# A change to a kernel

A Trainium2 kernel in Tile for eight cores. Each change is traced through the code before it is run; then its result is given, and at the end why.

## The inputs

From the reference program:

~~~python
D_MODEL = 1024
BATCH = 1
SEQ = 256
DEPTH = 1
GRID_W = 64
D_MIX = D_MODEL
HEAD_DIM = 64
N_Q_HEADS = 8
N_KV_HEADS = 2
GQA_GROUP = N_Q_HEADS // N_KV_HEADS
ATTN_W = N_Q_HEADS * HEAD_DIM
KV_W = N_KV_HEADS * HEAD_DIM
LRU_W = D_MIX - ATTN_W
LRU_BLOCKS = 8
LRU_BW = LRU_W // LRU_BLOCKS
LRU_C = 8.0
CONV_W = 4
CONV_PAD_L = 2
ROPE_THETA = 10000.0
ROPE_HALF = HEAD_DIM // 2
Q_BLOCK = 128
N_EXPERTS = 32
TOP_K = 4
D_FF = D_MODEL
SWIGLU_ALPHA = 1.702
SWIGLU_LIMIT = 7.0
MOE_BLOCK = 256
NORM_EPS = 1e-5
IN_W = ATTN_W + 2 * KV_W + 2 * LRU_W
kernel_name = 'hybrid_attn_rglru_moe_encoder'
_drawn_inputs = setup_float32
def setup_float32(seed: int = 0) -> dict:
    key = jax.random.key(0)
    ks = jax.random.split(key, 32)
    f32 = jnp.float32
    L = DEPTH
    def nrm(k, shape, fan_in):
        return jax.random.normal(k, shape, f32) * (fan_in ** -0.5)
    def gain(k, shape):
        return 1.0 + 0.05 * jax.random.normal(k, shape, f32)
    def bias(k, shape, s=0.01):
        return s * jax.random.normal(k, shape, f32)
    u = jax.random.uniform(ks[10], (L, 2, LRU_W), f32, minval=0.9, maxval=0.999)
    sgm = u ** (1.0 / LRU_C)
    lru_lam = jnp.log(sgm) - jnp.log1p(-sgm)
    return {
        'x': jax.random.normal(ks[0], (BATCH, SEQ, D_MODEL), f32),
        'norm1_g': gain(ks[1], (L, D_MODEL)),
        'w_in': nrm(ks[2], (L, D_MODEL, IN_W), D_MODEL),
        'q_norm_g': gain(ks[3], (L, HEAD_DIM)),
        'k_norm_g': gain(ks[4], (L, HEAD_DIM)),
        'conv_w': nrm(ks[5], (L, CONV_W, LRU_W), CONV_W),
        'conv_b': bias(ks[6], (L, LRU_W)),
        'lru_wa': nrm(ks[7], (L, 2, LRU_BLOCKS, LRU_BW, LRU_BW), LRU_BW),
        'lru_ba': bias(ks[8], (L, 2, LRU_W), 0.1),
        'lru_wi': nrm(ks[9], (L, 2, LRU_BLOCKS, LRU_BW, LRU_BW), LRU_BW),
        'lru_bi': bias(ks[11], (L, 2, LRU_W), 0.1),
        'lru_lam': lru_lam,
        'attn_out_g': gain(ks[12], (L, ATTN_W)),
        'lru_out_g': gain(ks[13], (L, LRU_W)),
        'w_out': nrm(ks[14], (L, D_MIX, D_MODEL), D_MIX),
        'norm2_g': gain(ks[15], (L, D_MODEL)),
        'w_router': nrm(ks[16], (L, D_MODEL, N_EXPERTS), D_MODEL),
        'b_router': bias(ks[17], (L, N_EXPERTS)),
        'w_gate': nrm(ks[18], (L, N_EXPERTS, D_MODEL, D_FF), D_MODEL),
        'b_gate': bias(ks[19], (L, N_EXPERTS, D_FF)),
        'w_up': nrm(ks[20], (L, N_EXPERTS, D_MODEL, D_FF), D_MODEL),
        'b_up': bias(ks[21], (L, N_EXPERTS, D_FF)),
        'w_down': nrm(ks[22], (L, N_EXPERTS, D_FF, D_MODEL), D_FF),
        'b_down': bias(ks[23], (L, N_EXPERTS, D_MODEL)),
        'final_g': gain(ks[24], (D_MODEL,)),
    }
def setup_float32(seed=0):
    import zlib
    import numpy as np
    out = dict(_drawn_inputs(seed))
    spreads = {}
    factors = {'b_gate': 8.0, 'b_up': 23.963, 'b_down': 8.0}
    for name, (base, spread) in spreads.items():
        noise = np.random.default_rng([zlib.crc32(name.encode()), seed]).standard_normal(out[name].shape)
        drawn = base * np.exp(spread * noise) if base else spread * noise
        out[name] = __import__('jax').numpy.asarray(drawn.astype(out[name].dtype))
    for name, factor in factors.items():
        out[name] = (out[name] * factor).astype(out[name].dtype)
    return out
def setup_inputs():
    return {k: jnp.asarray(v).astype(jnp.bfloat16) for k, v in setup_float32(0).items()}
~~~

## The kernel

This version passes the check below. Parts that the changes do not touch are left out, as marked.

~~~python
import math
import numpy as np
import ml_dtypes
import concourse.bass as bass
from concourse import mybir
BF = mybir.dt.bfloat16
FH = mybir.dt.float16
F32 = mybir.dt.float32
ALU = mybir.AluOpType
ACT = mybir.ActivationFunctionType
AX = mybir.AxisListType
GROUPS = [list(range(8))]
CAP = 128
RING = 50
OUTST = 4
def input_shard_spec():
    c = ("core_a", "core_b", "hbm")
    return {
        "conv_w": (None, None, c),
        "conv_b": (None, c),
        "lru_wa": (None, None, c, None, None),
        "lru_wi": (None, None, c, None, None),
# ... lines 23 to 36 left out
def _consts():
# ... lines 38 to 43 left out
    cs = np.concatenate([np.cos(ang), np.sin(ang)], 1).astype(np.float32)
    p = np.arange(128)
    rot = np.zeros((128, 128))
    for m in range(128):
        if m % 32 < 16:
            rot[m + 16, m] = -1.0
        else:
            rot[m - 16, m] = 1.0
    blk64 = (p[:, None] // 64 == p[None, :] // 64) * 1.0
    b4 = (p[:, None] % 64 // 2 == p[None, :] % 64 // 2) * 1.0
# ... lines 54 to 60 left out
    cb = np.concatenate([rot, blk64, sel2, utri, iota1, b4, ind], 1).astype(bf)
    return np.eye(128).astype(bf), cs, cb
def kernel(tc, ins, outs):
    nc = tc.nc
    out = outs[0]
    id_np, cs_np, cb_np = _consts()
    id_d = nc.inline_tensor(id_np, name="const_ident")
    cs_d = nc.inline_tensor(cs_np, name="const_rope")
    cb_d = nc.inline_tensor(cb_np, name="const_tab")
    pid = nc.partition_id()
    kvh = pid // 4
    V, S, G, T = nc.vector, nc.scalar, nc.gpsimd, nc.tensor
    EACT = mybir.EngineType.Activation
    def rsqrt(dst, src, scale, bias, post=0.0):
        S.activation(dst, src, ACT.Ln, scale=scale, bias=bias)
        S.activation(dst, dst, ACT.Exp, scale=-0.5, bias=post)
    with tc.sbuf_pool(name="const", bufs=1) as cp, tc.sbuf_pool(name="wring", bufs=RING) as wp, \
            tc.sbuf_pool(name="work", bufs=1) as sp:
        sync, act, pool = nc.sync, nc.scalar, nc.gpsimd
        eps = cp.tile([128, 4], F32, name="eps")
        V.memset(eps[:, 0:1], 1e-5)
        V.memset(eps[:, 1:2], 1e-30)
        V.memset(eps[0:64, 2:3], math.log(0.125))
        V.memset(eps[64:128, 2:3], 0.0)
        V.memset(eps[:, 3:4], 1e-6)
        mhalf = cp.tile([128, 1], F32, name="mhalf")
        V.memset(mhalf[:], -0.5)
        ones = cp.tile([128, 128], BF, name="ones")
        V.memset(ones[:], 1.0)
        xn = sp.tile([128, 2, 1024], BF, name="xn")
        win = sp.tile([128, 8, 384], BF, name="win")
        wsrc = ins["w_in"][0].rearrange("(k p) n -> p k n", p=128)
        def load_win(o, base, idx):
# ... lines 94 to 111 stand in the diff
        sel2 = cb[:, 256:258]
        utri, iota1, b4 = [cb[:, 258 + i * 128:386 + i * 128] for i in range(3)]
        ind5 = cb[:, 642:1154]
        Ra = sp.tile([8, 128], BF, name="Ra")
        Rb = sp.tile([3, 128], BF, name="Rb")
        g2r = sp.tile([8, 128], BF, name="g2r")
        pool.dma_start(out=Ra[0:4, 0:64], in_=ins["conv_w"][0])
# ... lines 119 to 128 stand in the diff
        wo = sp.tile([128, 8, 128], BF, name="wo")
        for h in range(2):
            sync.dma_start(out=wo[64 * (1 - h):64 * (1 - h) + 64, :, :],
                           in_=ins["w_out"][0, 512 * h:512 * h + 512, :].rearrange("(r p) n -> p r n", p=64))
        xs = sp.tile([128, 2, 128], BF, name="xs")
        sync.dma_start(out=xs[:], in_=ins["x"][0].rearrange("(p c) n -> p c n", c=2)[:, :, bass.ds(pid * 128, 128)])
        wrb = sp.tile([128, 32], BF, name="wrb")
        sync.dma_start(out=wrb[:], in_=ins["w_router"][0])
        brb = sp.tile([128, 32], BF, name="brb")
        sync.dma_start(out=brb[:], in_=ins["b_router"][0, :].partition_broadcast(128))
        sync.dma_start(out=g2r[:], in_=ins["norm2_g"][0, :].rearrange("(k p) -> k p", p=128))
        gfb = sp.tile([128, 256], BF, name="gfb")
        bgu = sp.tile([128, 4, 2, 2, 128], BF, name="bgu")
        V.memset(bgu[:], 0.0)
        V.memset(bgu[0:5, :, 1, :, :], 1.0)
        bdn = sp.tile([4, 1024], BF, name="bdn")
        wt = {}
        hist = []
        def load_small(dst, src):
            return lambda: sync.dma_start(out=dst, in_=src)
        fg = ins["final_g"]
        small = [load_small(bdn[:], ins["b_down"][0])]
        for i, kk in enumerate(("b_gate", "b_up")):
            for hf in range(2):
                small.append(load_small(bgu[0:4, :, i, hf, :], ins[kk][0].rearrange("e (h j f) -> h j e f", h=2, j=4)[hf]))
        for hf in range(2):
            small.append(load_small(gfb[hf * 64:hf * 64 + 64, :],
                                    bass.AP(fg.tensor if isinstance(fg, bass.AP) else fg, hf * 512,
                                            [[0, 32], [256, 2], [1, 256]])))
        def load_w(dst, src, outst=OUTST):
            d = sync.dma_start(out=dst, in_=src)
            if len(hist) >= outst:
                tc.add_manual_dep(d.ins, hist[-outst].ins.name,
                                  mybir.DependencyInfo(mybir.DependencyClass.Sync, mybir.DependencyReason.DATA))
            hist.append(d)
        order = [(0, "w_gate"), (0, "w_up")]
        for e in range(1, 4):
            order += [(e, "w_gate"), (e - 1, "w_down"), (e, "w_up")]
        order.append((3, "w_down"))
        for e, k in order:
            if True:
                for j in range(8):
                    w = wp.tile([128, 1024], BF, name="wt", tag="wt")
                    wt[e, k, j] = w
                    if e < 3 or k != "w_down":
                        load_w(w[:], ins[k][0, e, 128 * j:128 * j + 128, :])
                        if len(hist) > 4 and small:
                            small.pop(0)()
        for hf in range(2):
            for j in range(8):
                load_w(wt[3, "w_down", j][:, hf * 512:hf * 512 + 512],
                       ins["w_down"][0, 3, 128 * j:128 * j + 128, hf * 512:hf * 512 + 512], 7)
        ev1f = sp.tile([128, 8, 132], F32, name="ev1f")
        ev1 = ev1f[:].bitcast(FH)
        ev2f = sp.tile([128, 8, 194], F32, name="ev2f")
        ev2 = ev2f[:].bitcast(BF)
        ev3 = sp.tile([128, 8, 256], BF, name="ev3")
        ev4 = sp.tile([128, 8, 256], BF, name="ev4")
        def xchg(dst, src, kind, stream=None):
            with tc.collective(replica_groups=GROUPS, shared_outs=[dst], sems=1, stream=stream or dst.name) as cc:
# ... lines 189 to 299 stand in the diff
            V.tensor_mul(qr[:], t2[lo, :], fac[lo, :])
            V.tensor_mul(kr[:], t2[hi, :], fac[hi, :])
            gt = q.tile([64, 256], F32, name="gt")
            V.tensor_copy(gt[:], hG[:])
            gx = q.tile([64, 256], F32, name="gx")
# ... lines 305 to 397 stand in the diff
                tc.sbuf_pool(name="rt", bufs=1) as rt:
            B = {}
            for tag in ("gu00", "gu01", "gu10", "gu11", "m1", "m0", "y0", "y1"):
                B[tag] = pp.tile([128, 512], F32, name=tag, tag=tag)
                V.memset(B[tag][:], 0.0)
            def b4d(tag):
                return B[tag][:].rearrange("p (a b) -> p a b", a=4)
            def bbf(tag):
                return B[tag][:].bitcast(BF)
            lgs = rt.tile([128, 66], F32, name="lgs")
            V.tensor_reduce(lgs[:], ev2f[:, :, 128:194].rearrange("p r f -> p f r"), AX.X, ALU.add)
            r2 = rt.tile([128, 2], F32, name="r2")
            rsqrt(r2[:], lgs[:, 64:66], 1.0 / 1024, eps[:, 0:1])
            lg = rt.tile([128, 2, 32], F32, name="lg")
            m8 = rt.tile([128, 2, 8], F32, name="m8")
            nmx = rt.tile([128, 2], F32, name="nmx")
            ex = rt.tile([128, 2, 32], F32, name="ex")
            em = rt.tile([128, 2, 32], F32, name="em")
            sme = rt.tile([128, 2], F32, name="sme")
            gts = rt.tile([128, 2, 4], F32, name="gts")
            mk = rt.tile([128, 2, 4], BF, name="mk")
            for c in range(2):
                V.scalar_tensor_tensor(lg[:, c, :], lgs[:, 32 * c:32 * c + 32], r2[:, c:c + 1], brb[:], ALU.mult, ALU.add)
                V.max(m8[:, c, :], lg[:, c, :])
                V.tensor_scalar(mk[:, c, :], lg[:, c, bass.ds(pid * 4, 4)], m8[:, c, 3:4], None, ALU.is_ge)
            pos = B["m0"][:, 0:8].rearrange("p (c e) -> p c e", c=2)
            T.matmul(pos[:, 0, :], utri, mk[:, 0, :], start=True, stop=True)
            T.matmul(pos[:, 1, :], utri, mk[:, 1, :], start=True, stop=False)
            T.matmul(pos[:, 1, :], ones[:], mk[:, 0, :], start=False, stop=True)
            cntp = B["m1"][0:1, 0:4]
            for c in range(2):
                T.matmul(cntp, ones[:, 0:1], mk[:, c, :], start=(c == 0), stop=(c == 1))
            cnt = rt.tile([1, 4], mybir.dt.int32, name="cnt")
            V.tensor_scalar(cnt[:], cntp, 1.0, float(CAP), ALU.max, ALU.min)
            pm = rt.tile([128, 2, 4], F32, name="pm")
            V.scalar_tensor_tensor(pm[:], pos, 1.0, mk[:], ALU.add, ALU.mult)
            Pm = rt.tile([128, 4, 2, CAP], BF, name="Pm")
            for e in range(4):
                for c in range(2):
                    V.tensor_scalar(Pm[:, e, c, :], iota1, pm[:, c, e:e + 1], r2[:, c:c + 1], ALU.is_equal, ALU.mult)
            V.tensor_scalar_mul(nmx[:], m8[:, :, 0], -1.0)
            for c in range(2):
                S.activation(ex[:, c, :], lg[:, c, :], ACT.Exp, bias=nmx[:, c:c + 1])
                V.scalar_tensor_tensor(em[:, c, :], lg[:, c, :], m8[:, c, 3:4], ex[:, c, :], ALU.is_ge, ALU.mult,
                                       accum_out=sme[:, c:c + 1])
            V.reciprocal(sme[:], sme[:])
            gb = rt.tile([128, 2, 4], BF, name="gb")
            for c in range(2):
                V.tensor_scalar_mul(gts[:, c, :], em[:, c, bass.ds(pid * 4, 4)], sme[:, c:c + 1])
            V.tensor_copy(gb[:], gts[:])
            Pg = rt.tile([128, 4, 2, CAP], BF, name="Pg")
            for e in range(4):
                for c in range(2):
                    G.tensor_scalar(Pg[:, e, c, :], iota1, pm[:, c, e:e + 1], gts[:, c, e:e + 1], ALU.is_equal, ALU.mult)
            gT = rt.tile([4, 2, 128], BF, name="gT")
            PgT = rt.tile([128, 4, 2, 128], BF, name="PgT")
            send = [rt.tile([128, 2, 512], BF, name=f"send{h}") for h in range(2)]
            ident8 = rt.tile([128, 128], BF, name="ident8")
            G.tensor_scalar_mul(ident8[:], ident[:], 0.125)
# ... lines 457 to 463 stand in the diff
            yTs, xgs, gus, ggs, sgs, hs_, yss = {}, {}, {}, {}, {}, {}, {}
            def gather(e):
                xg = xgs[e] = rt.tile([128, 8, CAP], BF, name=f"xg{e}")
                for hb in range(2):
                    pg_ = b4d(f"m{hb}")
# ... lines 469 to 477 stand in the diff
                kn = ("w_gate", "w_up")[i]
                ps = [b4d(f"gu{i}{hf}") for hf in range(2)]
                for hf in range(2):
                    T.matmul(ps[hf].shape_from_register(reg2[e]), bgu[:, e, i, hf, :],
                             ind5.rearrange("p (a b) -> p a b", a=4).shape_from_register(reg2[e]),
                             start=True, stop=False, skip_group_check=True)
                for k in range(8):
                    for hf in range(2):
                        for fc in range(4):
                            f = hf * 4 + fc
                            T.matmul(ps[hf][:, fc, :].shape_from_register(reg1[e]), wt[e, kn, k][:, f * 128:(f + 1) * 128],
                                     xgs[e][:, k, :].shape_from_register(reg1[e]),
                                     start=False, stop=(k == 7), skip_group_check=True)
                gus[e, i] = ps
                for hf in range(2):
                    if i == 0:
                        gg = ggs[e, hf] = q.tile([128, 4, CAP], BF, name=f"gg{hf}")
                        V.tensor_scalar_min(gg[:], ps[hf], 7.0)
                        sg = sgs[e, hf] = q.tile([128, 4, CAP], BF, name=f"sg{hf}")
                        S.activation(sg[:], gg[:], ACT.Sigmoid, scale=1.702)
                        V.tensor_mul(sg[:], sg[:], gg[:])
                    else:
                        if hf == 0:
                            hs_[e] = q.tile([128, 8, CAP], BF, name="h")
                        uu = ggs[e, hf]
                        V.tensor_scalar(uu[:], ps[hf], 8.0, -6.0, ALU.min, ALU.max)
                        V.tensor_mul(hs_[e][:, hf * 4:hf * 4 + 4, :], uu[:], sgs[e, hf][:])
            def down_a(e):
                yT = yTs[e] = q.tile([128, 8, CAP], BF, name="yT")
                ps = [b4d(f"y{hf}") for hf in range(2)]
                for hf in range(2):
                    for dc in range(4):
                        d = (hf * 4 + dc) * 128
                        for k in range(8):
                            T.matmul(ps[hf][:, dc, :].shape_from_register(reg1[e]), wt[e, "w_down", k][:, d:d + 128],
                                     hs_[e][:, k, :].shape_from_register(reg1[e]), start=(k == 0), stop=(k == 7),
                                     skip_group_check=True)
                S.copy(yT[:, 0:4, :], ps[0])
                V.tensor_copy(yT[:, 4:8, :], ps[1])
            def down_b(e):
                ys = yss[e] = rt.tile([128, 1024], BF, name=f"ys{e}")
                yt = bbf("y0")
                for dc in range(8):
                    T.transpose(yt[:, dc * 128:dc * 128 + 128], yTs[e][:, dc, :], ident[:])
                S.copy(ys[:, 0:512], yt[:, 0:512])
                V.tensor_copy(ys[:, 512:1024], yt[:, 512:1024])
            def gates_t():
                for c in range(2):
                    gtp = bbf("m1")[0:4, 0:128]
                    T.transpose(gtp, gb[:, c, :], ident[:])
                    S.copy(gT[:, c, :], gtp)
                for e in range(4):
                    pt_ = bbf(f"m{e % 2}")[:, 0:256].rearrange("p (c t) -> p c t", c=2)
                    for c in range(2):
                        T.transpose(pt_[:, c, :], Pg[:, e, c, :], ident[:])
                    S.copy(PgT[:, e, :, :], pt_)
# ... lines 534 to 537 left out
            def comb(hf, part):
                b = hf * 512
                for c in range(2):
                    if part == 0:
                        tag = f"m{c}" if hf == 0 else f"gu0{c}"
                        cm = cms[hf, c] = B[tag]
                        T.matmul(cm[:], ident8[:], ev2[:, 4 * hf:4 * hf + 4, c * 128:(c + 1) * 128], start=True, stop=False)
                        T.matmul(cm[:], gT[:, c, :], bdn[:, b:b + 512], start=False, stop=False)
                    for e in ((0, 1), (2,))[part]:
                        T.matmul(cms[hf, c][:], PgT[:, e, c, :], yss[e][:, b:b + 512], start=False, stop=False)
            def last(hf):
                b = hf * 512
                S.copy(ys[:, b:b + 256], y[hf][:, 0:256])
                V.tensor_copy(ys[:, b + 256:b + 512], y[hf][:, 256:512])
                for c in range(2):
                    T.matmul(cms[hf, c][:], PgT[:, 3, c, :], ys[:, b:b + 512], start=False, stop=True)
                S.copy(send[hf][:, 0, :], cms[hf, 0][:])
                V.tensor_copy(send[hf][:, 1, :], cms[hf, 1][:])
            def a2a(hf):
                hh = slice(hf * 64, hf * 64 + 64)
                xchg(ev3[hh], send[hf][:].rearrange("p c (q f) -> p (c q) f", q=2),
                     dict(rearrange="R (S a) b c -> S (a b) R c", sizes=dict(a=16)), stream=f"a2a{hf}")
            def reduce(hf):
                hh = slice(hf * 64, hf * 64 + 64)
                for r in range(8):
                    T.matmul(x3p[hh, :], ident[hh, hh], ev3[hh, r, :], start=(r == 0), stop=(r == 7))
                S.activation(jk[hh, :], x3p[hh, :], ACT.Square, accum_out=ss3[hh, :])
            def down3(hf):
                y[hf] = B[f"y{1 - hf}"]
                for k in range(8):
# ... lines 568 to 582 stand in the diff
            proj(2, 1)
            down_b(1)
            comb(0, 0)
            proj(3, 0)
            down_a(2)
            comb(1, 0)
            proj(3, 1)
            down_b(2)
            comb(0, 1)
            comb(1, 1)
            down3(0)
            last(0)
            a2a(0)
            down3(1)
            last(1)
            a2a(1)
            x3p = B["gu10"][:, 0:256]
            reduce(0)
            reduce(1)
            b4f = rt.tile([128, 128], F32, name="b4f")
            G.tensor_copy(b4f[:], b4)
            s3p = B["gu11"][:, 0:1]
            T.matmul(s3p, b4f[:], ss3[:], start=True, stop=True)
            man2.__exit__(None, None, None)
            r3 = rt.tile([128, 1], F32, name="r3")
            V.tensor_scalar(r3[:], s3p, 1.0 / 1024, 1e-5, ALU.mult, ALU.add)
            G.tensor_tensor(r3[:], r3[:], mhalf[:], ALU.pow)
            pay4 = rt.tile([128, 256], BF, name="pay4")
            V.scalar_tensor_tensor(pay4[:], x3p, r3[:], gfb[:], ALU.mult, ALU.mult)
            xchg(ev4[:], pay4[:], dict(repeat="R p f -> S p R f"))
# ... lines 613 to 616 left out
~~~

## The check

Each version is built for the chip and then run in the instruction-level simulator with its race detector on. The run must end, and the outputs must be finite and agree with the reference within bounds. A version can fail by a data race, a semaphore race, a deadlock, NaN or inf, wrong values, a read of memory that it has not written, or a refusal by the build. The simulator fills memory that was never written with NaN and refuses most reads of bytes that still belong to an earlier tile. Tile gives a tile its slot at its first write; tiles of one tag take their slots in the order in which the code first writes them, while other ready work may be reordered; a deadlock over slots is found when the kernel is built.

## Change 1, to the kernel above

~~~diff
--- before.py
+++ after.py
@@ -94,18 +94,15 @@
             sync.dma_start(out=win[:, :, o:o + 64], in_=wsrc[:, :, bass.ds(idx * 64 + base, 64)])
         for c in range(2):
             sync.dma_start(out=xn[:, c, :], in_=ins["x"][0, c * 128:(c + 1) * 128, :])
-        load_win(128, 768, pid)
         load_win(0, 0, pid)
         load_win(64, 512, kvh)
+        load_win(128, 768, pid)
         load_win(256, 1280, pid)
         load_win(320, 640, kvh)
         g1r = sp.tile([8, 128], BF, name="g1r")
         act.dma_start(out=g1r[:], in_=ins["norm1_g"][0, :].rearrange("(k p) -> k p", p=128))
         ident = cp.tile([128, 128], BF, name="ident")
         act.dma_start(out=ident[:], in_=id_d[:, :])
-        lw = sp.tile([64, 2, 2, 64], BF, name="lw")
-        act.dma_start(out=lw[:, 0, :, :], in_=ins["lru_wa"][0, :, 0].rearrange("d i j -> i d j"))
-        act.dma_start(out=lw[:, 1, :, :], in_=ins["lru_wi"][0, :, 0].rearrange("d i j -> i d j"))
         cb = cp.tile([128, cb_np.shape[1]], BF, name="cb")
         act.dma_start(out=cb[:], in_=cb_d[:, :])
         rot, blk64 = cb[:, 0:128], cb[:, 128:256]
@@ -119,10 +116,13 @@
         pool.dma_start(out=Ra[4:5, 0:64], in_=ins["conv_b"][0:1, :])
         for row, k in ((5, "lru_lam"), (6, "lru_ba"), (7, "lru_bi")):
             pool.dma_start(out=Ra[row:row + 1, :], in_=ins[k][0].flatten().unsqueeze(0))
+        pool.dma_start(out=Rb[0:1, 0:64], in_=ins["q_norm_g"][0:1, :])
+        pool.dma_start(out=Rb[0:1, 64:128], in_=ins["k_norm_g"][0:1, :])
+        lw = sp.tile([64, 2, 2, 64], BF, name="lw")
+        pool.dma_start(out=lw[:, 0, :, :], in_=ins["lru_wa"][0, :, 0].rearrange("d i j -> i d j"))
+        pool.dma_start(out=lw[:, 1, :, :], in_=ins["lru_wi"][0, :, 0].rearrange("d i j -> i d j"))
         cs = sp.tile([128, 2, 256], F32, name="cs")
         pool.dma_start(out=cs[0:64, :, :], in_=cs_d[:, :].rearrange("p (a t) -> p a t", a=2))
-        pool.dma_start(out=Rb[0:1, 0:64], in_=ins["q_norm_g"][0:1, :])
-        pool.dma_start(out=Rb[0:1, 64:128], in_=ins["k_norm_g"][0:1, :])
         pool.dma_start(out=Rb[1:2, 0:64], in_=ins["lru_out_g"][0:1, :])
         pool.dma_start(out=Rb[1:2, 64:128], in_=ins["attn_out_g"][0:1, :])
         pool.dma_start(out=Rb[2:3, :], in_=ins["norm2_g"][0:1, bass.ds(pid * 128, 128)])
@@ -189,111 +189,101 @@
                 (r,) = cc.sems
                 inc = cc.remote_dma_broadcast_einops(dst, src, remote_sem=r, **kind)
                 cc.wait_inc(r, inc, acquire=[dst])
-        identf = cp.tile([128, 128], F32, name="identf")
-        V.tensor_copy(identf[:], ident[:])
-        ident16 = cp.tile([128, 128], FH, name="ident16")
-        V.tensor_copy(ident16[:], ident[:])
         hi, lo = slice(64, 128), slice(0, 64)
+        ET = mybir.EngineType
         with tc.psum_pool(name="ps1", bufs=1) as pp, tc.sbuf_pool(name="p1", bufs=1) as q:
+            man = tc.manual_schedule(engines={ET.PE, ET.Activation, ET.DVE, ET.Pool})
+            man.__enter__()
+            S.preload_act_table_set("natural_log_exp_and_others")
             up = q.tile([128, 260], FH, name="up")
             V.memset(up[:], 0.0)
-            man = tc.manual_schedule(engines={EACT})
-            man.__enter__()
-            S.preload_act_table_set("natural_log_exp_and_others")
-            V.tensor_copy(Ra[0:5, 64:128], Ra[0:5, 0:64])
             junk = q.tile([128, 1024], BF, name="junk")
+            junk2 = q.tile([128, 1024], BF, name="junk2")
             ss1 = q.tile([128, 2], F32, name="ss1")
             r1n = q.tile([128, 2], F32, name="r1n")
             xs16 = q.tile([128, 2, 1024], FH, name="xs16")
+            ident16 = cp.tile([128, 128], FH, name="ident16")
+            identf = cp.tile([128, 128], F32, name="identf")
             S.activation(junk[:], xn[:, 0, :], ACT.Square, accum_out=ss1[:, 0:1])
-            junk2 = q.tile([128, 1024], BF, name="junk2")
+            rsqrt(r1n[:, 0:1], ss1[:, 0:1], 1.0 / 1024, eps[:, 0:1])
+            V.tensor_copy(ident16[:], ident[:])
             V.scalar_tensor_tensor(junk2[:], xn[:, 1, :], 1.0, xn[:, 1, :], ALU.mult, ALU.mult, accum_out=ss1[:, 1:2])
-            for c in range(2):
-                rsqrt(r1n[:, c:c + 1], ss1[:, c:c + 1], 1.0 / 1024, eps[:, 0:1])
-                V.tensor_scalar_mul(xs16[:, c, :], xn[:, c, :], r1n[:, c:c + 1])
+            rsqrt(r1n[:, 1:2], ss1[:, 1:2], 1.0 / 1024, eps[:, 0:1])
+            V.tensor_scalar_mul(xs16[:, 0, :], xn[:, 0, :], r1n[:, 0:1])
             prm = pp.tile([128, 32], F32, name="prm", tag="b7")
             T.matmul(prm[:, 0:8], g1r[:], ident[0:8, 0:8], start=True, stop=True)
             g1 = q.tile([128, 8], F32, name="g1")
             V.tensor_copy(g1[:], prm[:, 0:8])
+            V.tensor_scalar_mul(xs16[:, 1, :], xn[:, 1, :], r1n[:, 1:2])
+            xT = q.tile([128, 8, 256], FH, name="xT")
+            tps = [pp.tile([128, 4, 256], FH, name=f"tp{hb}", tag=f"b{hb}") for hb in range(2)]
+            for c in range(2):
+                for k in range(8):
+                    T.transpose(tps[k % 2][:, k // 2, c * 128:(c + 1) * 128], xs16[:, c, k * 128:(k + 1) * 128], ident16[:])
+            for k in range(8):
+                if k % 2:
+                    S.activation(xT[:, k, :], tps[1][:, k // 2, :], ACT.Copy, scale=g1[:, k:k + 1])
+                else:
+                    V.tensor_scalar_mul(xT[:, k, :], tps[0][:, k // 2, :], g1[:, k:k + 1])
+            V.tensor_copy(Ra[0:5, 64:128], Ra[0:5, 0:64])
+            G.tensor_copy(win[:, :, 192:256], win[:, :, 128:192])
+            hX = pp.tile([128, 256], F32, name="hX", tag="b3")
+            hA = pp.tile([128, 256], F32, name="hA", tag="b4")
+            hG = pp.tile([64, 256], F32, name="hG", tag="b5")
+            hV = pp.tile([128, 2, 64], F32, name="hV", tag="b6")
             T.matmul(prm[:, 8:16], Ra[:], ident[0:8, 0:8], start=True, stop=True)
+            for k in range(8):
+                T.matmul(hA[:], win[:, k, 0:128], xT[:, k, :], start=(k == 0), stop=(k == 7))
+            T.matmul(prm[:, 16:17], Rb[0:1, :], ident[0:1, 0:1], start=True, stop=True)
+            for k in range(8):
+                T.matmul(hX[:], win[:, k, 128:256], xT[:, k, :], start=(k == 0), stop=(k == 7))
             pa = q.tile([128, 8], F32, name="pa")
             V.tensor_copy(pa[:], prm[:, 8:16])
-            xT = q.tile([128, 8, 256], FH, name="xT")
-            tps = [pp.tile([128, 4, 256], FH, name=f"tp{hb}", tag=f"b{hb}") for hb in range(2)]
-            for c in range(2):
-                for k in range(8):
-                    T.transpose(tps[k // 4][:, k % 4, c * 128:(c + 1) * 128], xs16[:, c, k * 128:(k + 1) * 128], ident16[:])
-            G.tensor_copy(win[:, :, 192:256], win[:, :, 128:192])
+            dgw = q.tile([128, 4, 128], BF, name="dgw")
+            G.tensor_tensor(dgw[:], ident[:].unsqueeze(1).broadcast_to([128, 4, 128]),
+                            pa[:, 0:4].unsqueeze(2).broadcast_to([128, 4, 128]), ALU.mult)
             sa = q.tile([128, 2], F32, name="sa")
-            dgw = q.tile([128, 4, 128], BF, name="dgw")
             S.activation(sa[:, 0:1], pa[:, 5:6], ACT.Abs)
             S.activation(sa[:, 0:1], sa[:, 0:1], ACT.Exp, scale=-1.0)
             S.activation(sa[:, 0:1], sa[:, 0:1], ACT.Ln, bias=1.0)
-            for k in range(8):
-                if k % 2:
-                    S.activation(xT[:, k, :], tps[k // 4][:, k % 4, :], ACT.Copy, scale=g1[:, k:k + 1])
-                else:
-                    V.tensor_scalar_mul(xT[:, k, :], tps[k // 4][:, k % 4, :], g1[:, k:k + 1])
-            G.tensor_tensor(dgw[:], ident[:].unsqueeze(1).broadcast_to([128, 4, 128]),
-                            pa[:, 0:4].unsqueeze(2).broadcast_to([128, 4, 128]), ALU.mult)
+            pq = q.tile([128, 1], F32, name="pq")
+            V.tensor_copy(pq[:], prm[:, 16:17])
+            qg = q.tile([128, 256], FH, name="qg")
+            V.tensor_scalar_mul(qg[:], hA[:], pq[:])
+            sqk = q.tile([128, 256], BF, name="sqk")
+            S.activation(sqk[:], hA[:], ACT.Square)
+            nrm = pp.tile([128, 256], F32, name="nrm", tag="b7")
+            T.matmul(nrm[:], blk64, sqk[:], start=True, stop=True)
+            rq = pp.tile([128, 256], F32, name="rq", tag="b2")
+            T.matmul(rq[:], rot, qg[:], start=True, stop=True)
+            fac = q.tile([128, 256], F32, name="fac")
+            rsqrt(fac[:], nrm[:], 1.0 / 64, eps[:, 3:4], eps[:, 2:3])
+            G.tensor_copy(cs[hi, 0, :], cs[lo, 0, :])
+            t1 = q.tile([128, 256], F32, name="t1")
+            G.tensor_mul(t1[:], qg[:], cs[:, 0, :])
+            G.tensor_copy(cs[hi, 1, :], cs[lo, 1, :])
             spl = q.tile([128, 4], F32, name="spl")
+            bah = q.tile([128, 2], F32, name="bah")
+            G.tensor_scalar_mul(bah[:], pa[:, 6:8], 0.5)
             G.tensor_scalar(sa[:, 1:2], pa[:, 5:6], -1.0, 0.0, ALU.mult, ALU.max)
             G.tensor_add(spl[:, 0:1], sa[:, 0:1], sa[:, 1:2])
             G.tensor_scalar_mul(spl[:, 1:2], spl[:, 0:1], -4.0)
             G.tensor_scalar_mul(spl[:, 2:3], spl[:, 0:1], 4.0)
-            bah = q.tile([128, 2], F32, name="bah")
-            G.tensor_scalar_mul(bah[:], pa[:, 6:8], 0.5)
-            T.matmul(prm[:, 16:19], Rb[:], ident[0:3, 0:3], start=True, stop=True)
-            pb = q.tile([128, 3], F32, name="pb")
-            V.tensor_copy(pb[:], prm[:, 16:19])
-            G.tensor_copy(cs[hi, :, :], cs[lo, :, :])
-            hX = pp.tile([128, 256], F32, name="hX", tag="b3")
-            hA = pp.tile([128, 256], F32, name="hA", tag="b4")
-            hG = pp.tile([64, 256], F32, name="hG", tag="b5")
-            hV = pp.tile([128, 2, 64], F32, name="hV", tag="b6")
-            for k in range(8):
-                T.matmul(hX[:], win[:, k, 128:256], xT[:, k, :], start=(k == 0), stop=(k == 7))
-            for k in range(8):
-                T.matmul(hA[:], win[:, k, 0:128], xT[:, k, :], start=(k == 0), stop=(k == 7))
+            S.preload_act_table_set("exp_and_others")
             V.tensor_copy(up[:, 2:258], hX[:])
-            qg = q.tile([128, 256], FH, name="qg")
-            V.tensor_scalar_mul(qg[:], hA[:], pb[:, 0:1])
-            sqk = q.tile([128, 256], BF, name="sqk")
-            S.activation(sqk[:], hA[:], ACT.Square)
             xcp = pp.tile([128, 256], F32, name="xcp", tag="b0")
             for j in range(4):
                 T.matmul(xcp[:], dgw[:, j, :], up[:, j:j + 256], start=(j == 0), stop=(j == 3))
-            nrm = pp.tile([128, 256], F32, name="nrm", tag="b7")
-            T.matmul(nrm[:], blk64, sqk[:], start=True, stop=True)
+            for k in range(8):
+                T.matmul(hG[:], win[:, k, 256:320], xT[:, k, :], start=(k == 0), stop=(k == 7))
             xcb = q.tile([64, 256], FH, name="xcb")
-            S.activation(xcb[:], xcp[lo, :], ACT.Identity, bias=pa[lo, 4:5])
-            rq = pp.tile([128, 256], F32, name="rq", tag="b2")
-            T.matmul(rq[:], rot, qg[:], start=True, stop=True)
+            V.tensor_scalar_add(xcb[:], xcp[lo, :], pa[lo, 4:5])
             rp = pp.tile([128, 256], F32, name="rp", tag="b1")
             ip = pp.tile([128, 256], F32, name="ip", tag="b3")
             T.matmul(rp[:], lw[:, 0, :, :].rearrange("p a b -> p (a b)"), xcb[:], start=True, stop=True)
             T.matmul(ip[:], lw[:, 1, :, :].rearrange("p a b -> p (a b)"), xcb[:], start=True, stop=True)
-            fac = q.tile([128, 256], F32, name="fac")
-            rsqrt(fac[:], nrm[:], 1.0 / 64, eps[:, 3:4], eps[:, 2:3])
-            S.preload_act_table_set("exp_and_others")
-            for k in range(8):
-                T.matmul(hG[:], win[:, k, 256:320], xT[:, k, :], start=(k == 0), stop=(k == 7))
-            for c in range(2):
-                for k in range(8):
-                    T.matmul(hV[:, c, :], xT[:, k, c * 128:(c + 1) * 128], win[:, k, 320:384],
-                             start=(k == 0), stop=(k == 7))
-            t1 = q.tile([128, 256], F32, name="t1")
-            G.tensor_mul(t1[:], qg[:], cs[:, 0, :])
             t2 = q.tile([128, 256], F32, name="t2")
             V.tensor_mul(t2[:], rq[:], cs[:, 1, :])
-            xc = q.tile([128, 256], F32, name="xc")
-            V.tensor_scalar_add(xc[:], xcp[:], pa[:, 4:5])
-            thr_ = q.tile([128, 256], F32, name="thr_")
-            S.activation(thr_[:], rp[:], ACT.Tanh, scale=0.5, bias=bah[:, 0:1])
-            tz = q.tile([128, 256], F32, name="tz")
-            S.activation(tz[:], thr_[:], ACT.Tanh, scale=spl[:, 2:3], bias=spl[:, 2:3])
-            thi = q.tile([128, 256], F32, name="thi")
-            S.activation(thi[:], ip[:], ACT.Tanh, scale=0.5, bias=bah[:, 1:2])
             V.tensor_add(t2[:], t2[:], t1[:])
             qr = q.tile([64, 256], FH, name="qr")
             kr = q.tile([64, 256], FH, name="kr")
@@ -305,93 +295,135 @@
             G.tensor_mul(gx[:], gt[:], gt[:])
             G.tensor_scalar(gx[:], gx[:], 0.044715, 1.0, ALU.mult, ALU.add)
             G.tensor_mul(gx[:], gx[:], gt[:])
-            S.activation(gx[:], gx[:], ACT.Tanh, scale=0.7978845608028654)
-            vs = q.tile([128, 2, 64], FH, name="vs")
-            S.copy(vs[:], hV[:])
-            S.preload_act_table_set("natural_log_exp_and_others")
+            thr_ = q.tile([128, 256], F32, name="thr_")
+            S.activation(thr_[:], rp[:], ACT.Tanh, scale=0.5, bias=bah[:, 0:1])
+            tz = q.tile([128, 256], F32, name="tz")
+            S.activation(tz[:], thr_[:], ACT.Tanh, scale=spl[:, 2:3], bias=spl[:, 2:3])
+            thi = q.tile([128, 256], F32, name="thi")
+            S.activation(thi[:], ip[:], ACT.Tanh, scale=0.5, bias=bah[:, 1:2])
+            sm = q.tile([128, 2], F32, name="sm")
+            pes, scs = [], []
+            nm = q.tile([128, 2], F32, name="nm")
+            for c in range(2):
+                sc = pp.tile([128, 256], F32, name=f"sc{c}", tag=("b4", "b7")[c])
+                scs.append(sc)
+                T.matmul(sc[:], qr[:, c * 128:(c + 1) * 128], kr[:], start=True, stop=True)
+                V.tensor_reduce(nm[:, c:c + 1], sc[:], AX.X, ALU.max, negate=True)
+            for c in range(2):
+                for k in range(8):
+                    T.matmul(hV[:, c, :], xT[:, k, c * 128:(c + 1) * 128], win[:, k, 320:384],
+                             start=(k == 0), stop=(k == 7))
+            xc = q.tile([128, 256], F32, name="xc")
+            V.tensor_scalar_add(xc[:], xcp[:], pa[:, 4:5])
             den = q.tile([128, 256], F32, name="den")
             V.scalar_tensor_tensor(den[:], tz[:], 1.0, tz[:], ALU.add, ALU.mult)
             av = q.tile([128, 256], F32, name="av")
+            S.activation(gx[:], gx[:], ACT.Tanh, scale=0.7978845608028654)
+            S.preload_act_table_set("natural_log_exp_and_others")
             S.activation(den[:], den[:], ACT.Ln, bias=eps[:, 1:2])
             S.activation(den[:], den[:], ACT.Exp, scale=-0.5)
             S.activation(av[:], thr_[:], ACT.Exp, scale=spl[:, 1:2], bias=spl[:, 1:2])
+            for c in range(2):
+                pe = q.tile([128, 256], FH, name=f"pe{c}")
+                pes.append(pe)
+                S.activation(pe[:], scs[c][:], ACT.Exp, bias=nm[:, c:c + 1], accum_out=sm[:, c:c + 1])
             xi = q.tile([128, 256], F32, name="xi")
             V.scalar_tensor_tensor(xi[:], thi[:], 1.0, xc[:], ALU.add, ALU.mult)
             V.scalar_tensor_tensor(xi[:], xi[:], 0.7071067811865476, tz[:], ALU.mult, ALU.mult)
-            pT = pp.tile([128, 2, 256], FH, name="pT", tag="b5")
-            pTs = q.tile([128, 2, 256], FH, name="pTs")
-            sm = q.tile([128, 2], F32, name="sm")
-            pes, scs = [], []
-            nm = q.tile([128, 2], F32, name="nm")
-            for c in range(2):
-                sc = pp.tile([128, 256], F32, name=f"sc{c}", tag=("b4", "b7")[c])
-                T.matmul(sc[:], qr[:, c * 128:(c + 1) * 128], kr[:], start=True, stop=True)
-                V.tensor_reduce(nm[:, c:c + 1], sc[:], AX.X, ALU.max, negate=True)
-                pe = q.tile([128, 256], FH, name=f"pe{c}")
-                pes.append(pe)
-                S.activation(pe[:], sc[:], ACT.Exp, bias=nm[:, c:c + 1], accum_out=sm[:, c:c + 1])
+            vs = q.tile([128, 2, 64], FH, name="vs")
+            V.tensor_copy(vs[:], hV[:])
+            V.scalar_tensor_tensor(gx[:], gx[:], 1.0, gt[:], ALU.add, ALU.mult)
             V.tensor_mul(xi[:], xi[:], den[:])
             hs = q.tile([128, 256], F32, name="hs")
             V.tensor_tensor_scan(hs[lo, :], av[lo, :], xi[lo, :], 0.0, ALU.mult, ALU.add)
-            V.tensor_tensor_scan(hs[hi, ::-1], av[hi, ::-1], xi[hi, ::-1], 0.0, ALU.mult, ALU.add)
             V.reciprocal(sm[:], sm[:])
+            pT = pp.tile([128, 2, 256], FH, name="pT", tag="b5")
+            pTs = q.tile([128, 2, 256], FH, name="pTs")
             for c in range(2):
                 V.tensor_scalar_mul(pes[c][:], pes[c][:], sm[:, c:c + 1])
                 for s2 in range(2):
                     T.transpose(pT[:, s2, c * 128:(c + 1) * 128], pes[c][:, s2 * 128:(s2 + 1) * 128], ident16[:])
-            V.tensor_copy(pTs[:, 0, :], pT[:, 0, :])
-            S.copy(pTs[:, 1, :], pT[:, 1, :])
+            V.tensor_tensor_scan(hs[hi, ::-1], av[hi, ::-1], xi[hi, ::-1], 0.0, ALU.mult, ALU.add)
+            S.copy(pTs[:], pT[:])
             at = pp.tile([64, 256], F32, name="at", tag="b0")
             for s2 in range(2):
                 T.matmul(at[:], vs[:, s2, :], pTs[:, s2, :], start=(s2 == 0), stop=(s2 == 1))
+            prb = pp.tile([128, 2], F32, name="prb", tag="b1")
+            T.matmul(prb[:], Rb[0:3, :], ident[0:3, 1:3], start=True, stop=True)
+            pb = q.tile([128, 2], F32, name="pb")
+            S.copy(pb[:], prb[:])
             pay1f = q.tile([128, 132], F32, name="pay1f")
             pay1 = pay1f[:].bitcast(FH)
             sq = q.tile([128, 256], BF, name="sq")
-            S.activation(sq[hi, :], at[:], ACT.Square)
-            V.tensor_scalar_mul(pay1[hi, 0:256], at[:], pb[hi, 1:2])
-            V.scalar_tensor_tensor(gx[:], gx[:], 1.0, gt[:], ALU.add, ALU.mult)
             hsum = q.tile([64, 256], F32, name="hsum")
             V.tensor_add(hsum[:], hs[hi, :], hs[lo, :])
             lru = q.tile([64, 256], F32, name="lru")
             V.scalar_tensor_tensor(lru[:], hsum[:], 0.5, gx[:], ALU.mult, ALU.mult)
+            V.tensor_scalar_mul(pay1[lo, 0:256], lru[:], pb[lo, 0:1])
+            S.activation(sq[hi, :], at[:], ACT.Square)
             S.activation(sq[lo, :], lru[:], ACT.Square)
-            V.tensor_scalar_mul(pay1[lo, 0:256], lru[:], pb[lo, 1:2])
+            V.tensor_scalar_mul(pay1[hi, 0:256], at[:], pb[hi, 0:1])
             ssp = pp.tile([128, 4], F32, name="ssp", tag="b2")
             for c in range(2):
                 T.matmul(ssp[:, 2 * c:2 * c + 2], sq[:, c::2], sel2, start=True, stop=True)
             V.tensor_copy(pay1f[:, 128:132], ssp[:])
             xchg(ev1f[:], pay1f[:], dict(repeat="R p f -> S p R f"))
-            wr = q.tile([128, 32], F32, name="wr")
-            G.tensor_scalar_mul(wr[:], wrb[:], pb[:, 2:3])
-            g2p = pp.tile([128, 8], F32, name="g2p", tag="b1")
+            wr16 = q.tile([128, 32], FH, name="wr16")
+            V.tensor_scalar_mul(wr16[:], wrb[:], pb[:, 1:2])
+            xsp = pp.tile([128, 2, 128], BF, name="xsp", tag="b6")
+            for c in range(2):
+                T.transpose(xsp[:, c, :], xs[:, c, :], ident[:])
+            xsT = q.tile([128, 2, 128], BF, name="xsT")
+            V.tensor_copy(xsT[:], xsp[:])
+            wop = pp.tile([128, 8, 128], BF, name="wop", tag="b1")
+            for r in range(8):
+                T.transpose(wop[:, r, :], wo[:, r, :], ident[:])
+            woT = q.tile([128, 8, 128], BF, name="woT")
+            S.copy(woT[:, 0:4, :], wop[:, 0:4, :])
+            V.tensor_copy(woT[:, 4:8, :], wop[:, 4:8, :])
+            xlp = pp.tile([128, 2, 32], F32, name="xlp", tag="b5")
+            for c in range(2):
+                T.matmul(xlp[:, c, :], xsT[:, c, :], wr16[:], start=True, stop=True)
+            wrp = pp.tile([128, 8, 32], F32, name="wrp", tag="b0")
+            for r in range(8):
+                T.matmul(wrp[:, r, :], woT[:, r, :], wr16[:], start=True, stop=True)
+            xlg = q.tile([128, 2, 32], F32, name="xlg")
+            V.tensor_copy(xlg[:], xlp[:])
+            wor = q.tile([128, 8, 32], FH, name="wor")
+            V.tensor_copy(wor[:], wrp[:])
+            g2p = pp.tile([128, 8], F32, name="g2p", tag="b2")
             T.matmul(g2p[:], g2r[:], ident[0:8, 0:8], start=True, stop=True)
             g2 = sp.tile([128, 8], F32, name="g2")
-            V.tensor_copy(g2[:], g2p[:])
+            S.copy(g2[:], g2p[:])
+            V.tensor_copy(identf[:], ident[:])
             ssr = q.tile([128, 4], F32, name="ssr")
             V.tensor_reduce(ssr[:], ev1f[:, :, 128:132].rearrange("p r f -> p f r"), AX.X, ALU.add)
             ral = q.tile([128, 4], F32, name="ral")
             rsqrt(ral[:], ssr[:], 1.0 / 512, eps[:, 0:1])
             psL = pp.tile([128, 2, 128], F32, name="psL", tag="b3")
             psA = pp.tile([128, 2, 128], F32, name="psA", tag="b4")
+            lgL = pp.tile([128, 2, 32], F32, name="lgL", tag="b6")
+            lgA = pp.tile([128, 2, 32], F32, name="lgA", tag="b7")
             for c in range(2):
                 for r in range(8):
                     T.matmul(psL[:, c, :], ev1[lo, r, c:256:2], wo[lo, r, :], start=(r == 0), stop=(r == 7))
                     T.matmul(psA[:, c, :], ev1[hi, r, c:256:2], wo[hi, r, :], start=(r == 0), stop=(r == 7))
+            for c in range(2):
+                for r in range(8):
+                    T.matmul(lgL[:, c, :], ev1[lo, r, c:256:2], wor[lo, r, :], start=(r == 0), stop=(r == 7))
+                    T.matmul(lgA[:, c, :], ev1[hi, r, c:256:2], wor[hi, r, :], start=(r == 0), stop=(r == 7))
             x2 = q.tile([128, 2, 128], F32, name="x2")
             pay2f = q.tile([128, 194], F32, name="pay2f")
             pay2 = pay2f[:].bitcast(BF)
-            x2p = pp.tile([128, 2, 128], F32, name="x2p", tag="b5")
-            x2T = q.tile([128, 2, 128], F32, name="x2T")
-            lgp = pp.tile([128, 2, 32], F32, name="lgp", tag="b6")
             for c in range(2):
                 V.scalar_tensor_tensor(x2[:, c, :], psL[:, c, :], ral[:, 2 * c:2 * c + 1], xs[:, c, :], ALU.mult, ALU.add)
-                V.scalar_tensor_tensor(x2[:, c, :], psA[:, c, :], ral[:, 2 * c + 1:2 * c + 2], x2[:, c, :], ALU.mult, ALU.add)
-                S.activation(junk[:, 0:128], x2[:, c, :], ACT.Square, accum_out=pay2f[:, 192 + c:193 + c])
-                G.tensor_copy(pay2[:, c * 128:(c + 1) * 128], x2[:, c, :])
-                T.transpose(x2p[:, c, :], x2[:, c, :], identf[:])
-                V.tensor_copy(x2T[:, c, :], x2p[:, c, :])
-                T.matmul(lgp[:, c, :], x2T[:, c, :], wr[:], start=True, stop=True)
-            V.tensor_copy(pay2f[:, 128:192], lgp[:].rearrange("p c n -> p (c n)"))
+                V.scalar_tensor_tensor(pay2[:, c * 128:(c + 1) * 128], psA[:, c, :], ral[:, 2 * c + 1:2 * c + 2],
+                                       x2[:, c, :], ALU.mult, ALU.add)
+                S.activation(junk[:, 0:128], pay2[:, c * 128:(c + 1) * 128], ACT.Square, accum_out=pay2f[:, 192 + c:193 + c])
+            for c in range(2):
+                V.scalar_tensor_tensor(xlg[:, c, :], lgL[:, c, :], ral[:, 2 * c:2 * c + 1], xlg[:, c, :], ALU.mult, ALU.add)
+                V.scalar_tensor_tensor(pay2f[:, 128 + 32 * c:160 + 32 * c], lgA[:, c, :], ral[:, 2 * c + 1:2 * c + 2],
+                                       xlg[:, c, :], ALU.mult, ALU.add)
             xchg(ev2f[:], pay2f[:], dict(repeat="R p f -> S p R f"))
             man.__exit__(None, None, None)
         with tc.psum_pool(name="ps2", bufs=1) as pp, tc.sbuf_pool(name="moe", bufs=2) as q, \
@@ -457,7 +489,7 @@
             man2 = tc.manual_schedule(engines={mybir.EngineType.PE})
             man2.__enter__()
             reg1, reg2 = {}, {}
-            for e in range(4):
+            def load_count(e):
                 n = T.value_load(cnt[0:1, e:e + 1], min_val=1, max_val=CAP)
                 reg1[e], reg2[e] = T.shape_register(2 * e), T.shape_register(2 * e + 1)
                 T.move_shape([reg1[e], reg2[e]], [[(1, n)], [(1, n), (CAP, 4)]])
@@ -469,9 +501,13 @@
                     for kk in range(4):
                         k = hb * 4 + kk
                         for c in range(2):
-                            T.matmul(pg_[:, kk, :].shape_from_register(reg1[e]), ev2[:, k, c * 128:(c + 1) * 128],
-                                     Pm[:, e, c, :].shape_from_register(reg1[e]),
-                                     start=(c == 0), stop=(c == 1))
+                            if e == 0:
+                                T.matmul(pg_[:, kk, :], ev2[:, k, c * 128:(c + 1) * 128], Pm[:, e, c, :],
+                                         start=(c == 0), stop=(c == 1))
+                            else:
+                                T.matmul(pg_[:, kk, :].shape_from_register(reg1[e]), ev2[:, k, c * 128:(c + 1) * 128],
+                                         Pm[:, e, c, :].shape_from_register(reg1[e]),
+                                         start=(c == 0), stop=(c == 1))
                     V.tensor_tensor(xg[:, 4 * hb:4 * hb + 4, :], pg_,
                                     g2[:, 4 * hb:4 * hb + 4].unsqueeze(2).broadcast_to([128, 4, CAP]), ALU.mult)
             def proj(e, i):
@@ -568,15 +604,19 @@
                     T.matmul(y[hf][:], hs_[3][:, k, :], wt[3, "w_down", k][:, hf * 512:hf * 512 + 512],
                              start=(k == 0), stop=(k == 7))
             gather(0)
+            load_count(0)
+            proj(0, 0)
+            load_count(1)
             gather(1)
-            proj(0, 0)
             proj(0, 1)
+            load_count(2)
             gather(2)
             proj(1, 0)
             down_a(0)
             gates_t()
             proj(1, 1)
             down_b(0)
+            load_count(3)
             gather(3)
             proj(2, 0)
             down_a(1)
~~~

### Trace

1. The hunks in order.
 - Loads: `load_win(128, ...)` becomes third. The `lw` loads move from the act queue to the pool queue. The `Rb[0:1]` loads go before `cs`.
 - Front: the manual schedule widens from Activation to PE, Activation, DVE and Pool. `tps` is split by `k % 2`. `prm` (b7) gives `pq` from `Rb[0:1]`; a new `prb` (b1) gives a two-column `pb`.
 - Attention and LRU: the same arithmetic in a new order, and `xcb` and `vs` move to DVE.
 - Router: `wr16`, `xsp` (b6), `wop` (b1), `xlp` (b5), `wrp` (b0), `lgL` (b6) and `lgA` (b7) replace the fp32 transpose of `x2`. `pay2` is written directly.
 - MoE: `load_count(e)` is called piecemeal, and `gather(0)` uses full width.

2. Loads. `lw` is written by two pool DMAs into `lw[:, 0]` and `lw[:, 1]`, and its first reader is the `rp` matmul. `win` columns 0..383 are still covered by five calls (0, 64, 128, 256, 320). All three `Rb` rows are written before the `prb` matmul reads `Rb[0:3, :]`. The new queue for `lw` is an ordinary SWDGE copy without transpose, and the innermost run, `j`, is contiguous.

3. Can the wider manual order deadlock over PSUM slots? Each tag has one slot, so there is no cycle over a slot if each tenant's last access precedes the next tenant's first write in program order.
 - b0: `tps[0]` is last read at `xT` k=6; then `xcp`, last read by `xc`; then `at`, last read by `pay1[hi, ...]`; then `wrp`.
 - b1: `tps[1]` (last `xT` k=7), `rp` (read by `thr_`), `prb` (read by `S.copy(pb[:], prb[:])`), `wop`.
 - b2: `rq` (read by `t2`), `ssp` (read by `pay1f`), `g2p`.
 - b3: `hX` (read by `up`, before the `ip` matmul), `ip` (read by `thi`), `psL`.
 - b4: `hA` (read by `qg` and `sqk`), `sc0` (read by `nm` and `pe0`), `psA`.
 - b5: `hG` (read by `gt`), `pT` (read by `S.copy(pTs[:], pT[:])`), `xlp`.
 - b6: `hV` (read by `vs`), `xsp` (read by `xsT`), `lgL`.
 - b7: `prm` (last read by `pq`, before the `nrm` matmul), `nrm` (read by `rsqrt(fac)`), `sc1`, `lgA`.
 Every handover points forward, so the stated order has no cycle in it.

4. `prm` now takes columns 8:16 and then 16:17 before either is copied out. Does the second `start=True` destroy `pa`'s source? The Trainium skill on PSUM states that `first_mm` clears has-written bits over the bank and leaves the data. No later matmul accumulates onto 8:16, so `V.tensor_copy(pa[:], prm[:, 8:16])` gets its values.

5. `tps` split. For k=0: `tps[0][:, 0]`; k=3: `tps[1][:, 1]`; k=7: `tps[1][:, 3]`. The readers use `tps[1][:, k // 2, :]` for odd k on ScalarE and `tps[0][:, k // 2, :]` for even k on DVE. Indices match, and the two engines read different banks. Each tile is 4·256·2 = 2048 bytes, one bank.

6. Parameter columns. `ident[0:1, 0:1]` selects row 0 of `Rb`, the q and k gains, into `pq`. `ident[0:3, 1:3]` selects row 1 into `pb[:, 0]` and row 2 into `pb[:, 1]`. Row 1 holds `lru_out_g` then `attn_out_g`; the uses `pb[lo, 0:1]` and `pb[hi, 0:1]` match. Row 2 is the local `norm2_g` slice, used as `pb[:, 1:2]` for `wr16`. The old indices 1 and 2 shifted down consistently.

7. Attention and LRU order. `dgw` follows `pa`, and `xcp` follows `dgw` and `up`. `t1` reads `cs[:, 0, :]` after the first half copy, and `t2` reads `cs[:, 1, :]` after the second. `thr_` and `tz` need `bah` and `spl`, both already issued on Pool. `den` follows `tz`; `xi` needs `thi`, `xc`, `tz`; its product with `den` follows the Ln and Exp. `gx` gets its Tanh before the `(gx + 1) * gt` line. `vs` precedes `at`. Both scans precede `hsum`. Nothing is consumed before its write.

8. Activation sets. Ln for `sa` and `fac` precedes `exp_and_others`. Between that preload and the return to `natural_log_exp_and_others`, ScalarE runs only Tanh, which the skill lists in `exp_and_others`. Ln and Exp come after the return.

9. Is the new router algebra right? `wop[n, r, p]` is `wo[p, r, n]` transposed, so `wrp[p, r, e]` is the sum over n of `wo[p, r, n] * wr16[n, e]`. `lgL[t, c, e]` sums `ev1[lo, r, ...]` with `wor[lo, r, :]`; `lgA` does the other half. `xlp` is the `xs` part. With `ral[:, 2 * c]` and `ral[:, 2 * c + 1]` applied per token, the total equals `x2 @ wr`. The sum over ranks in `lgs` is unchanged.

10. Operands. `wor` and `woT` are fully written: 0:4 by ScalarE and 4:8 by DVE for `woT`. ScalarE and DVE both read b1, a possible bank collision; Tile serializes two engines on one bank within a tensor. `wop` is 8·128·2 = 2048 bytes, exactly one bank, and a bf16 transpose output in PSUM keeps the input dtype. bf16 against fp16 operands already appear in `rot` with `qg`. Each new `scalar_tensor_tensor` has one PSUM input.

11. Row tiles: `lgL` uses partitions 0..63 and `lgA` 64..127, a pair that must not share a bank. They are b6 and b7, as `psL` and `psA` are b3 and b4. The row-tile warning of the PSUM page is met.

12. Is `pay2f` complete before `xchg(ev2f)`? fp32 columns 0:128 are `pay2` 0:256 for c=0,1; columns 128:160 and 160:192 come from `lgA`; 192 and 193 come from the Square accumulators. All 194 are written. The square uses the bf16-rounded value, a small change.

13. Could fp16 `wr16` and `wor` flip top-4 choices? Relative rounding is about 2^-12 per weight, averaging over 1024 terms to a few 1e-4 of a logit of order one. `ev1` was already fp16. A rare near-tie may swap experts with nearly equal gates. This is a residual risk, not a shown failure.

14. MoE. `load_count(0)` precedes `proj(0, 0)`, the first use of `reg2[0]`; `load_count(1)` precedes `gather(1)`, `load_count(2)` precedes `gather(2)`, `load_count(3)` precedes `gather(3)`. `gather(0)` needs no register and writes all 128 columns from a fully written `Pm[:, 0]`. PE is manually ordered. Weight consumption still starts `proj(0,0)`, `proj(0,1)`, `proj(1,0)`, `down_a(0)`, so ring releases keep their order.

15. Exchanges. The collective bodies do not change, and no Pool compute now sits between the two. Where the exchange's own instructions are placed under a four-engine manual schedule is not shown by the printed lines. No printed line makes a wait precede its send.

16. Weighing. No ordering, indexing or legality fault was found. The riskiest new access is the reuse of b6 by `xsp` and then `lgL`, closed by `V.tensor_copy(vs[:], hV[:])` and `V.tensor_copy(xsT[:], xsp[:])` standing earlier. Residual doubts are fp16 routing and the wider manual schedule. The forecast is a pass.

Verdict before the run: it passes the check (chance of passing: 79 in 100).

### Result

The version passed the check.

## Why change 1 passed

A near version deadlocked:

~~~text
concourse.bass_interp.DeadlockException: Deadlock detected!
Tile nrm_475 (needed by I-476, InstMatmult from kernel.py::256) is waiting for a slot of tag 'b7' of pool 'ps1' (bufs=1); all of that tag's slots are held by prm_405.
[cut]
~~~

From that version to this one:

~~~diff
--- before.py
+++ after.py
@@ -349,7 +349,8 @@
             for s2 in range(2):
                 T.matmul(at[:], vs[:, s2, :], pTs[:, s2, :], start=(s2 == 0), stop=(s2 == 1))
-            T.matmul(prm[:, 17:19], Rb[0:3, :], ident[0:3, 1:3], start=True, stop=True)
+            prb = pp.tile([128, 2], F32, name="prb", tag="b1")
+            T.matmul(prb[:], Rb[0:3, :], ident[0:3, 1:3], start=True, stop=True)
             pb = q.tile([128, 2], F32, name="pb")
-            S.copy(pb[:], prm[:, 17:19])
+            S.copy(pb[:], prb[:])
             pay1f = q.tile([128, 132], F32, name="pay1f")
             pay1 = pay1f[:].bitcast(FH)
~~~

Tag `b7` has one slot, since `ps1` is opened with `bufs=1`, and this change puts a PE, Activation, DVE and Pool manual order over its tenants. In the passing version `prm` holds `b7` first. Its last access is `V.tensor_copy(pq[:], prm[:, 16:17])`, which stands before `T.matmul(nrm[:], blk64, sqk[:], start=True, stop=True)`, the first write of `nrm`. The slot is therefore free when the fixed order reaches `nrm`.

The line that keeps this right is `prb = pp.tile([128, 2], F32, name="prb", tag="b1")`. It sends the late parameter product, which needs all three rows of `Rb`, to another bank. `b1` is free by then: `rp` was last read by the `thr_` Tanh, earlier in the code.

The near version wrote `prm[:, 17:19]` and copied it to `pb` after the `at` matmuls. `prm` then had accesses after the first write of `nrm`, yet `nrm` needs the slot that `prm` frees only after them. The late `prm` matmul takes no data from `nrm`, but in the fixed PE order it stands behind the `nrm` matmul, so each waits for the other. The message names exactly this pair: `nrm_475` waits for `b7`, held by `prm_405`. The message shows the holding; the release rule behind it is Tile's, where a tile's release depends on all its accessors: a slot passes on only after its holder's last access.

The trace in hindsight. The forecast was right. Step 3 decided it: it lists `prm` (last read by `pq`, before the `nrm` matmul) and `prb` on `b1` between `rp` and `wop`, the two facts that separate this version from the near one. One step is false, without bearing on the verdict: step 2 says that five `load_win` calls cover `win` columns 0..383, but each call writes 64 columns, 320 in all, and columns 192..255 are filled by `G.tensor_copy(win[:, :, 192:256], win[:, :, 128:192])`, which stands before the `hX` matmuls that read them. Step 13's rounding estimate rests on a rough guess about near-ties; the pass settles that the values stay within bounds for these inputs. Step 15 left the placement of the exchange's own instructions open, and the pass settles that the build accepts it. Chip behaviour was not run.

To carry over. When a change fixes the order of several engines over single-slot PSUM tags, list each tag's tenants in code order and check that every access to one tenant, late small reads included, stands before the next tenant's first write.
